# A change to a kernel

A Trainium2 kernel in raw Bass. Each change is traced through the code before it is run; then its result is given, and at the end why.

## The inputs

From the reference program:

~~~python
D_MODEL = 1024
BATCH = 1
SEQ = 128
DEPTH = 1
DEC_BATCH = 1
DEC_SEQ = 512
PAST_LEN = 256
GRID_W = 64
D_CONV = 512
CONV_K = 31
D_MLSTM = 512
N_HEADS = 4
HEAD_DIM = D_MLSTM // N_HEADS
CHUNK = 64
N_GROUPS = 4
EXPERTS_PER_GROUP = 4
N_EXPERTS = N_GROUPS * EXPERTS_PER_GROUP
TOP_K_IN_GROUP = 2
D_EXPERT = 256
N_ADA = 6
EPS = 1e-6
N_IN = 2 * D_CONV + 4 * D_MLSTM + 4 * N_HEADS + 2 * D_MODEL
kernel_name = 'hybrid_conv_mlstm_hmoe_diffusion_step'
_drawn_inputs = setup_inputs
def setup_inputs(seed: int = 0) -> dict:
    key = jax.random.key(seed)
    ks = jax.random.split(key, 32)
    nrm = lambda k, shape, s: jax.random.normal(k, shape, jnp.float32) * s
    D = D_MODEL
    f_bias = jnp.linspace(3.0, 6.0, N_HEADS, dtype=jnp.float32)
    gate_sel = jnp.array([0.0, 1.0], jnp.float32)[None, None, :, None]
    b_gates = nrm(ks[12], (DEPTH, 2, 2, N_HEADS), 0.1) + gate_sel * f_bias
    return {
        'x_prompt': nrm(ks[0], (BATCH, SEQ, D), 1.0),
        'x_sample': nrm(ks[1], (DEC_BATCH, DEC_SEQ, D), 1.0),
        'state_C': nrm(ks[2], (DEC_BATCH, DEPTH, 2, N_HEADS, HEAD_DIM, HEAD_DIM), 0.3),
        'state_n': nrm(ks[3], (DEC_BATCH, DEPTH, 2, N_HEADS, HEAD_DIM), 0.3),
        'state_m': nrm(ks[4], (DEC_BATCH, DEPTH, 2, N_HEADS), 0.5),
        'c': nrm(ks[5], (DEC_BATCH, D), 1.0),
        'c_ctx': nrm(ks[6], (D,), 1.0),
        'norm1_g': 1.0 + nrm(ks[7], (DEPTH, D), 0.05),
        'w_ada': nrm(ks[8], (DEPTH, D, N_ADA * D), 0.5 * D ** -0.5),
        'b_ada': nrm(ks[9], (DEPTH, N_ADA * D), 0.02),
        'w_in': nrm(ks[10], (DEPTH, D, N_IN), D ** -0.5),
        'b_in': nrm(ks[11], (DEPTH, N_IN), 0.02),
        'b_gates': b_gates,
        'w_dw': nrm(ks[13], (DEPTH, CONV_K, D_CONV), CONV_K ** -0.5),
        'b_dw': nrm(ks[14], (DEPTH, D_CONV), 0.02),
        'conv_ln_g': 1.0 + nrm(ks[15], (DEPTH, D_CONV), 0.05),
        'conv_ln_b': nrm(ks[16], (DEPTH, D_CONV), 0.02),
        'w_conv_out': nrm(ks[17], (DEPTH, D_CONV, D), D_CONV ** -0.5),
        'mlstm_hn_g': 1.0 + nrm(ks[18], (DEPTH, D_MLSTM), 0.05),
        'w_mlstm_out': nrm(ks[19], (DEPTH, D_MLSTM, D), D_MLSTM ** -0.5),
        'w_o': nrm(ks[20], (DEPTH, D, D), D ** -0.5),
        'norm2_g': 1.0 + nrm(ks[21], (DEPTH, D), 0.05),
        'w_rg': nrm(ks[22], (DEPTH, D, N_GROUPS), D ** -0.5),
        'b_rg': nrm(ks[23], (DEPTH, N_GROUPS), 0.01),
        'w_re': nrm(ks[24], (DEPTH, D, N_EXPERTS), D ** -0.5),
        'b_re': nrm(ks[25], (DEPTH, N_EXPERTS), 0.01),
        'w_e_gate': nrm(ks[26], (DEPTH, N_EXPERTS, D, D_EXPERT), D ** -0.5),
        'w_e_up': nrm(ks[27], (DEPTH, N_EXPERTS, D, D_EXPERT), D ** -0.5),
        'w_e_down': nrm(ks[28], (DEPTH, N_EXPERTS, D_EXPERT, D), D_EXPERT ** -0.5),
        'norm_final_g': 1.0 + nrm(ks[29], (D,), 0.05),
    }
def setup_inputs(seed=0):
    import zlib
    import numpy as np
    out = dict(_drawn_inputs(seed))
    spreads = {}
    factors = {'state_C': 8.0,
     'state_n': 8.0,
     'state_m': 8.0,
     'b_dw': 8.0,
     'conv_ln_g': 6.649,
     'conv_ln_b': 7.014,
     'mlstm_hn_g': 8.0,
     'norm2_g': 2.88,
     'b_rg': 8.0,
     'b_re': 7.197}
    for name, (base, spread) in spreads.items():
        noise = np.random.default_rng([zlib.crc32(name.encode()), seed]).standard_normal(out[name].shape)
        drawn = base * np.exp(spread * noise) if base else spread * noise
        out[name] = __import__('jax').numpy.asarray(drawn.astype(out[name].dtype))
    for name, factor in factors.items():
        out[name] = (out[name] * factor).astype(out[name].dtype)
    return out
~~~

## The kernel

This version passes the check below. Parts that the changes do not touch are left out, as marked.

~~~python
from contextlib import ExitStack
import concourse.bass as bass
from concourse import mybir
P = 128
D = 1024
KT = D // P
TP, TL = 128, 512
T = TP + TL
NT = T // P
HALF = T // 2
H, HD = 4, 128
DI = H * HD
# ... lines 13 to 21 left out
YW = UW - 2 * PADW
NE, GE, NG = 16, 4, 4
# ... lines 24 to 29 left out
NS = NB + NB % 2
FILL = (NS - NE) // 2
CH = 2048
RING = 4
NGRP, GRP = 4, 32
NRAW_ADA = 8
# ... lines 36 to 42 left out
MUL, ADD, SUB, MAX, MIN = ALU.mult, ALU.add, ALU.subtract, ALU.max, ALU.min
V_CTX, V_C, V_G1, V_BSH, V_BSC, V_BA, V_BGA, V_BQ, V_BK, V_BV, V_BO, V_BMA, V_BMB, V_BDW, V_LG, V_LB, V_HN, NV = (
    0, 8, 16, 24, 32, 40, 44, 48, 52, 56, 60, 64, 72, 80, 84, 88, 92, 96)
C_A, C_GA, C_Q, C_K, C_V, C_O, C_IF = 0, 512, 1024, 1536, 2048, 2560, 3072
# ... lines 47 to 71 left out
UNITS = units()
G0 = len(UNITS)
WCOL = {"a": C_A, "ga": C_GA, "q": C_Q, "k": C_K, "v": C_V, "o": C_O, "gma": C_MA, "gmb": C_MB}
ZKINDS = tuple(WCOL)
def psum_tiles():
    out, by_unit = [], []
    for kind, i in UNITS:
# ... lines 79 to 82 left out
            mine = [(kind, 2 * i), (kind, 2 * i + 1)]
            if kind == "v" and i == 0:
                mine = [("gate", 0)] + mine
# ... lines 86 to 92 stand in the diff
def halved(g):
    return sum(kind != "ada" for kind, _ in UNITS[:g + 1])
# ... lines 95 to 101 stand in the diff
def chunk_order(first):
    return [0, 1, 2, 3, 4] if first == 0 else [0, 4, 3, 2, 1]
def build(nc, a, out):
    top = ExitStack()
    block_stack = ExitStack()
    def sem(name):
        return top.enter_context(nc.semaphore(name))
    def keep(name, shape, dt=F32):
        return top.enter_context(nc.sbuf_tensor(name, shape, dt))
# ... lines 111 to 114 left out
    ident = keep("ident", [P, P])
    identb = keep("identb", [P, P], BF16)
    ones = keep("ones", [P, P])
    onesb = keep("onesb", [P, P], BF16)
    mask = keep("mask", [P, 2, P], BF16)
    vcol = keep("vcol", [P, NV])
    taps = keep("taps", [P, CK * CT])
    cs = keep("cs", [P, KT, GRP])
    pick = keep("pick", [P, GRP])
# ... lines 124 to 129 stand in the diff
    bqs = keep("bqs", [P, CT])
    lgs = keep("lgs", [P, CT])
    K = 1024
    spans = []
    def place(name, at, shape, dt=F32):
        with ExitStack() as s:
            if at:
                s.enter_context(nc.sbuf_tensor(f"gap_{name}", [P, int(at)], mybir.dt.uint8))
            t = s.enter_context(nc.sbuf_tensor(name, shape, dt))
        return t
    w_h = place("w_h", 138 * K, [P, RING, CH], F32R)
    w_l = place("w_l", 170 * K, [P, RING, CH], F32R)
    w_raw = place("w_raw", 170 * K, [P, RING, CH])
    w_more = place("w_more", 138 * K, [P, RING, CH])
    hh = place("hh", 0, [P, KT, T], F32R)
    hl = place("hl", 20 * K, [P, KT, T], F32R)
    qt = place("qt", 40 * K, [P, H, T])
    kt = place("kt", 50 * K, [P, H, T])
    ktok = place("ktok", 60 * K, [P, H, NT, HD])
    VT0 = 70 * K
    vtok = place("vtok", VT0, [P, H, NT, HD + 1])
    SG0 = 80 * K + 256
    sga = place("sga", SG0, [P, KT, T])
# ... lines 153 to 159 stand in the diff
    pt = place("pt", SM0 + 4352, [P, 2, P])
    kw = place("kw", SM0 + 5376, [P, 2, P])
    st = place("st", SM0 + 6400, [P, T])
    cn = place("cn", SM0 + 8960, [P, 2, HD + 1])
    inter = place("inter", SM0 + 8960 + 1056, [P, HD + 1])
    num = place("num", SM0 + 8960 + 1056 + 544, [P, NT, HD + 1])
    dn = place("dn", SM0 + 8960 + 1056 + 544 + 2592, [P, 3, NT])
    cn0 = place("cn0", SM0 + 13248, [P, 2, HD + 1])
    cout = place("cout", SM0 + 13248 + 1056, [P, HD + 1])
# ... lines 169 to 174 stand in the diff
    lsq = place("lsq", SM0 + 6144, [P, 2, YW])
    hsq = place("hsq", 50 * K, [P, H * NT, HD])
    hrs = place("hrs", SM0 + 12288, [P, 3, H * NT])
    junk = place("junk", SG0, [P, NT, D])
    x5 = place("x5", 40 * K, [P, NT, D])
# ... lines 180 to 182 left out
    wgh = place("wgh", 63 * K, [P, KT, P], F32R)
    wgl = place("wgl", 67 * K, [P, KT, P], F32R)
    xt = place("xt", SG0, [P, KT, T])
    sgt = place("sgt", 40 * K, [P, 2, T])
    at = place("at", 45 * K, [P, 2, T])
    vt = place("vt", SG0, [P, 2, T])
    gz = place("gz", SG0 + 5 * K, [P, 6, T])
# ... lines 190 to 246 left out
    psum = top.enter_context(nc.psum_tensor("psum", [P, 8, 512], F32))
    flat = psum[:, :, :].rearrange("p b n -> p (b n)")
    x_in = [sem(f"x_in{i}") for i in range(NT)]
    vec_in, gw_in, late_in = sem("vec_in"), sem("gw_in"), sem("late_in")
    c_in, lo_early = sem("c_in"), sem("lo_early")
    more_in = [sem(f"more_in{i}") for i in range(RING)]
    state_in = [sem(f"state_in{i}") for i in range(2)]
    raw_in = [sem(f"raw_in{i}") for i in range(RING)]
    consts = sem("consts")
    down_in = [sem(f"down_in{i}") for i in range(2)]
    hi_done = sem("hi_done")
# ... lines 258 to 260 left out
    z_done = sem("z_done")
    z_free = sem("z_free")
    act_step = sem("act_step")
    dve_step = sem("dve_step")
    pe_start, cols_done = sem("pe_start"), sem("cols_done")
    x_ss, x_inv, x_rstd, x_scaled = sem("x_ss"), sem("x_inv"), sem("x_rstd"), sem("x_scaled")
# ... lines 267 to 273 stand in the diff
    u_done = sem("u_done")
    turn_done, turn_free = sem("turn_done"), sem("turn_free")
# ... lines 276 to 287 left out
        sem(n) for n in ("hn_inv", "hn_rstd", "hn_scaled", "hn_pe", "hmt_done"))
    o_done = sem("o_done")
    conv_step, ln_pe, ln_cent, ln_sq, ln_inv, ln_rstd, ln_norm, ln_y = (
        sem(n) for n in ("conv_step", "ln_pe", "ln_cent", "ln_sq", "ln_inv", "ln_rstd", "ln_norm", "ln_y"))
# ... lines 292 to 301 left out
        sem(n) for n in ("h2_ss", "h2_inv", "h2_rstd", "h2_dve", "h2_pe", "h2_ev", "lg_done"))
# ... lines 303 to 310 left out
        sem(n) for n in ("gu_done", "sil_done", "act_done", "at_done", "a_hi", "a_lo"))
# ... lines 312 to 315 left out
        sem(n) for n in ("f_scaled", "f_both", "f_gated", "f_sum", "f_ss", "f_inv", "f_rstd", "f_out"))
# ... lines 317 to 337 left out
    def head_psum(h):
        at = (6, 4)[h % 2] * 512
# ... lines 340 to 380 left out
    def routing(dve, then):
# ... lines 382 to 399 left out
        then(dve.scalar_tensor_tensor(out=plane(10, GE), in0=plane(9, GE), scalar=NEG, in1=plane(7, GE), op0=MUL, op1=ADD))
# ... lines 401 to 412 left out
        incl, base, blk, place_in = r1[:, 10, 0:NE], r1[:, 10, NE:2 * NE], full(11), full(12)
# ... lines 414 to 420 left out
        then(dve.scalar_tensor_tensor(out=base, in0=base, scalar=float(NE - 1), in1=iota[:, 0:NE], op0=ADD, op1=SUB))
        wide = lambda ap: ap.unsqueeze(1).to_broadcast([P, NT, NE])
        then(dve.tensor_tensor(blk, q, wide(base), ADD))
        then(dve.scalar_tensor_tensor(out=blk, in0=q, scalar=0.0, in1=blk, op0=ALU.is_gt, op1=MUL))
        then(dve.tensor_tensor(blk, blk, wide(iota[:, 0:NE]), ADD))
        then(dve.scalar_tensor_tensor(out=place_in, in0=q, scalar=-float(CAP), in1=pos, op0=MUL, op1=ADD))
# ... lines 427 to 440 left out
        for i in range(2):
            ins = dve.tensor_tensor(ob[:, i, :, 1, :], obh[:, i, :, :], over(iota[:, 0:NT], NS), MUL)
# ... lines 443 to 445 left out
        then(dve.scalar_tensor_tensor(out=r1[:, 17, 0:NS], in0=r1[:, 16, NS:2 * NS], scalar=float(P), in1=r1[:, 16, 0:NS],
                                      op0=MUL, op1=ADD))
        dve.tensor_copy(slot_i[:, :], r1[:, 17, 0:NS]).then_inc(slots, 1)
        then(dve.scalar_tensor_tensor(out=pair_of(6), in0=pair_of(2), scalar=float(CAP), in1=pair_of(4), op0=MUL, op1=ADD))
# ... lines 450 to 476 left out
    def experts_pool(pool):
# ... lines 478 to 492 left out
        def body(j, ahead, last=False):
            for s in range(2):
# ... lines 495 to 500 left out
                pool.tensor_tensor(down_l[s][:, 0, :], down_raw[s][:, 0, :], down_h[:, s, :].bitcast(F32),
                                   SUB).then_inc(d_lo, 1)
# ... lines 503 to 514 left out
        for t in range(NT):
            for i, buf in enumerate((ya, yb)):
                pool.indirect_dma_start(out=buf[:, t, :], out_offset=None, in_=y_d,
                                        in_offset=bass.IndirectOffsetOnAxis(ap=row_i[:, t, i:i + 1], axis=0),
                                        bounds_check=NS * CAP - 1).then_inc(yg_in[t], 16)
# ... lines 520 to 525 stand in the diff
        for g in LOAD_ORDER:
            kind, i = UNITS[g]
            src = wsrc(kind, i)
            if RING <= g < NRAW_ADA:
                sp.dma_start(chunk(w_more, g % RING, src.shape[1]), src).then_inc(more_in[g % RING], 16)
                continue
# ... lines 532 to 537 stand in the diff
                             a["x_sample"][0, (n % (NT - 1)) * P:(n % (NT - 1) + 1) * P, :]).then_inc(y_st[n % 2], 16)
            if g >= NRAW_ADA + RING and UNITS[g - RING][0] == "ada":
                ada = UNITS[g - RING][1]
                sp.wait_ge(z_free, TILE_AT["ada", ada] + 1)
                for v in range(2):
                    sp.dma_start(mod_d[NGRP * v:NGRP * (v + 1), (ada - 8) * 256:(ada - 7) * 256],
                                 modrow[v:P:GRP, :]).then_inc(mod_st, 16)
        def gate_up(s, b, pick, first):
            for c, name in enumerate(("w_e_gate", "w_e_up")):
# ... lines 547 to 549 left out
                else:
                    sp.wait_ge(gu_done, b - 1)
                sp.dma_start(chunk(w_raw, slot, KT), pick(a[name], "(p k) n -> p k n")).then_inc(raw_in[slot], 16)
        def down_weights(s, b, pick, first):
            if not first:
                sp.wait_ge(e_used, b - 1)
            sp.dma_start(chunk(down_raw[s], 0, 2), pick(a["w_e_down"], "(k p) n -> p k n")).then_inc(down_in[s], 16)
# ... lines 557 to 561 left out
        def h2_store(t):
            sp.wait_ge(h2_dve, t + 1)
# ... lines 564 to 592 left out
    def _(pool):
# ... lines 594 to 612 left out
        pool.affine_select(out=mask[:, 1, :], in_=mask[:, 1, :], compare_op=ALU.is_ge, fill=NEG, base=0,
                           pattern=[[-1, P]], channel_multiplier=1).then_inc(consts, 1)
        for g in range(NRAW_ADA, LOW_BY_DVE[0]):
            if g == UNIT_AT["v", 0] - 1:
                pool.wait_ge(h_lo, KT)
                pool.memset(gz[0:64, 5, :], 1.0).then_inc(consts, 1)
                pool.wait_ge(consts, 15)
                pool.memset(gz[0:32, 5, 0:T:P], 0.0).then_inc(consts, 1)
                pool.memset(gz[32:64, 5, P - 1:T:P], 0.0).then_inc(consts, 1)
                pool.wait_ge(consts, 17)
            if UNITS[g][0] == "ada" or g in EARLY_LOW:
                continue
            pool.wait_ge(hi_done, halved(g))
            pool.tensor_tensor(w_l[:, g % RING, :], w_raw[:, g % RING, :], w_h[:, g % RING, :].bitcast(F32),
                               SUB).then_inc(lo_done, 1)
        experts_pool(pool)
    @block.tensor
    def _(pe):
        def turn(dst, src, n=P):
            return pe.transpose(dst, src, ident[0:n, 0:n])
        pe.wait_ge(consts, 2)
        pe.wait_ge(c_in, 32)
        turn(psum[:, 7, 128:144], vrow[0:16, :], 16).then_inc(pe_start, 1)
        pe.wait_ge(cs_done, 1)
        def turn_vectors():
# ... lines 638 to 643 stand in the diff
                n = 2 * t + q
# ... lines 645 to 663 stand in the diff
                pe.wait_ge(h_lo, k + 1)
                for x, (w, r) in enumerate(((wh(k), hh), (wh(k), hl), (wl(k), hh))):
                    for q in range(2):
                        mm = pe.matmul(psum[:, p + q, 0:HALF], w, r[:, k, q * HALF:(q + 1) * HALF],
                                       start=(k == 0 and x == 0), stop=(k == KT - 1 and x == 2))
                if hook:
                    hook(k)
# ... lines 671 to 676 stand in the diff
            if n:
                pe.wait_ge(turn_free, n)
            src = vt[:, h % 2, :] if kind == "v" else kt[:, h, :]
            for t in range(NT):
                mm = turn(flat[:, 4 * 512 + t * P:4 * 512 + (t + 1) * P], src[:, t * P:(t + 1) * P])
            mm.then_inc(turn_done, 1)
        def gates_turn():
            pe.wait_ge(gate_rows, 1)
            pe.wait_ge(turn_free, 2 * H)
# ... lines 686 to 688 left out
            for t in range(NT):
                turn(psum[:, 6, t * 64:(t + 1) * 64], gz[0:64, 3, t * P:(t + 1) * P], 64)
            for ci, (h, d) in enumerate(CHAINS):
                col = 64 + 32 * d + h
                mm = pe.matmul(psum[:, 7, ci * NT:(ci + 1) * NT], ident[64:128, col:col + 1].to_broadcast([64, P]),
                               gz[64:128, 4, (0 if d else P - 1):T:P], start=True, stop=True)
            mm.then_inc(gate_pe, 1)
        def exponents(ci):
# ... lines 697 to 706 stand in the diff
            if ci:
                pe.wait_ge(num_done, NT * ci)
# ... lines 709 to 750 left out
        def channel_sums(n):
            for c in range(CT):
                if n == 0:
                    pe.wait_ge(hmt_done, H)
                    pe.wait_ge(conv_step, CK * CT)
                    src = conv[:, accp(c), 0:YW]
                else:
                    pe.wait_ge(ln_sq, c + 1)
                    src = lsq[:, c % 2, :]
# ... lines 760 to 766 left out
        def low_ready(g):
            if g in LOW_BY_DVE:
                pe.wait_ge(lo_part, LOW_PARTS * (LOW_BY_DVE.index(g) + 1))
            elif g in EARLY_LOW:
                pe.wait_ge(lo_early, EARLY_LOW.index(g) + 1)
            elif g in LATE_LOW:
                pe.wait_ge(lo_late, LATE_LOW.index(g) + 1)
# ... lines 774 to 785 stand in the diff
                    rows = slice(GRP * (k % NGRP), GRP * (k % NGRP + 1))
                    mm = pe.matmul(psum[rows, p, 0:256], cs[:, k, :], raw[:, g % RING, k * 256:(k + 1) * 256],
                                   start=(k < NGRP), stop=(k >= KT - NGRP))
# ... lines 789 to 804 stand in the diff
            if kind == "v" and i == 0:
                pe.wait_ge(wg_lo, 4)
# ... lines 807 to 829 left out
        for half in range(2):
            g = UNIT_AT["wc", half]
            low_ready(g + 1)
            for m in range(4):
                for br in range(2):
# ... lines 835 to 841 left out
                    for k in range(4):
                        if half == 0 and m == 0:
                            pe.wait_ge(b_lo, 4 * br + k + 1)
                        cols = slice(k * 512 + m * P, k * 512 + (m + 1) * P)
# ... lines 846 to 859 left out
        def logits(t):
# ... lines 861 to 864 left out
            for k in range(KT):
                rows = slice(GRP * (k % NGRP), GRP * (k % NGRP + 1))
# ... lines 867 to 930 left out
        def down(s, b, first=False):
# ... lines 932 to 937 left out
            for q in range(2):
                cols = lambda w, j: w[:, j * D + q * 512:j * D + (q + 1) * 512]
# ... lines 940 to 944 left out
        def body(j, first, last):
            for s in range(2):
# ... lines 947 to 956 left out
                split_matmuls(pe, psum[:, s, :], [(xh[:, s, k, :], xl[:, s, k, :], both(wh, k), both(wl, k))
                                                  for k in range(KT)]).then_inc(gu_done, 1)
# ... lines 959 to 964 left out
    def _(act):
        def raw_hi(g):
            raw_landed(act, g)
# ... lines 968 to 974 stand in the diff
            act.dma_start(vrow[row:row + n, :], src.rearrange("(r p) -> r p", p=P)).then_inc(
                c_in if row in (V_CTX, V_C) else vec_in, 16)
        act.dma_start(drow[:, :], a["w_dw"][0].rearrange("k (c p) -> (k c) p", p=P)).then_inc(vec_in, 16)
        act.dma_start(wgr[:, :, :], a["w_in"][0, :, C_IF:C_MA].rearrange("(k p) n -> p k n", p=P)).then_inc(gw_in, 16)
# ... lines 979 to 981 left out
        for t in range(NT):
            act.wait_ge(x_in[t], 16)
            act.activation(junk[:, t, :], x5[:, t, :], ACT.Square, accum_out=rms[:, t:t + 1]).then_inc(x_ss, 1)
# ... lines 985 to 999 stand in the diff
                    act.activation(wgh[:, :, 64 * f + 32 * d:64 * f + 32 * d + H],
                                   wgr[:, :, 8 * d + 4 * f:8 * d + 4 * f + H], ACT.Copy).then_inc(wg_hi, 1)
        def input_turned(t):
            for q in range(2):
# ... lines 1004 to 1010 stand in the diff
                act.wait_ge(num_done, NT * (ci - 2) + 2)
            act.dma_start(cn0[:, ci % 2, 0:HD], a["state_C"][0, 0, d, h]).then_inc(state_in[ci % 2], 16)
            act.dma_start(cn0[:, ci % 2, HD:HD + 1], a["state_n"][0, 0, d, h].rearrange("(p o) -> p o", o=1)).then_inc(state_in[ci % 2], 16)
        def turned(kind, h):
            n = h if kind == "v" else H + h
            act.wait_ge(turn_done, n + 1)
            src = flat[:, 4 * 512:4 * 512 + T].rearrange("p (t n) -> p t n", t=NT)
            dst = vtok[:, h, :, 0:HD] if kind == "v" else ktok[:, h, :, :]
            act.activation(dst, src, ACT.Copy).then_inc(turn_free, 1)
        def gates():
            act.wait_ge(gate_abs, 1)
            act.activation(gz[0:64, 2, :], gz[0:64, 2, :], ACT.Exp, scale=-1.0).then_inc(act_step, 1)
            act.wait_ge(act_step, 1)
            act.activation(gz[0:64, 2, :], gz[0:64, 2, :], ACT.Ln, bias=1.0).then_inc(gate_ln, 1)
        def gates2():
            act.wait_ge(gate_max, 1)
            for d in range(2):
                act.dma_start(out["new_m"][0, 0, d].rearrange("(h o) -> h o", o=1),
                              mend[32 * d:32 * d + H, :]).then_inc(m_st, 16)
            act.activation(gz[64:128, 4, :], gz[0:64, 1, :], ACT.Exp)
            act.activation(gz[0:64, 3, :], gz[0:64, 3, :], ACT.Exp, scale=-1.0).then_inc(gate_rows, 1)
# ... lines 1032 to 1037 left out
        def high_part(g, part):
            cols = slice(part * (CH // 2), (part + 1) * (CH // 2))
# ... lines 1040 to 1049 left out
        def chain(ci):
# ... lines 1051 to 1053 left out
            def weights(i):
# ... lines 1055 to 1057 left out
                src = psum[:, 4, (c - 1) * P:c * P] if c else psum[:, 5, 0:P]
# ... lines 1059 to 1084 left out
        def evacuate(tile, kind, i):
# ... lines 1086 to 1098 left out
            if (kind, i) == ("gmb", 7):
                act.wait_ge(ln_y, CT)
                act.wait_ge(o_done, H)
                for c in range(CT):
                    act.wait_ge(h_free, c + 1)
                    act.activation(hh[:, c, 0:TP], conv[:, accp(c), 0:TP], ACT.Copy)
                    act.activation(hh[:, c, TP:T].rearrange("p (r w) -> p r w", w=GW), lat(accp(c), U1 - U0), ACT.Copy).then_inc(b_hi, 1)
                for h in range(H):
                    if CT + h < KT - 1:
                        act.wait_ge(h_free, CT + h + 1)
                    else:
                        act.wait_ge(z_done, tile + 1)
                    act.activation(hh[:, CT + h, :], hmt[:, h, :], ACT.Copy).then_inc(b_hi, 1)
            act.wait_ge(z_done, tile + 1)
            bias = lambda base: vcol[:, base + i:base + i + 1]
            def z(dst, func, base, **more):
                act.activation(halves(dst), pair(tile), func, bias=bias(base), **more).then_inc(z_free, 1)
            if kind == "ada":
                if 1 <= tile <= NRAW_ADA:
# ... lines 1118 to 1124 stand in the diff
                z(sgt[:, i % 2, :], ACT.Sigmoid, V_BGA)
            elif kind == "a":
                z(at[:, i % 2, :], ACT.Identity, V_BA)
            elif kind == "gate":
                act.wait_ge(h_lo, KT)
                act.wait_ge(gsum_done, 1)
                act.activation(halves(gz[0:64, 0, :]), pair(tile, slice(0, 64)), ACT.Identity, bias=gsum[:, 0:1])
                act.activation(halves(gz[0:64, 1, :]), pair(tile, slice(64, P)), ACT.Identity,
                               bias=gsum[:, 1:2]).then_inc(z_free, 1)
# ... lines 1134 to 1145 left out
            elif kind == "q":
                act.wait_ge(u_done, CT)
                act.activation(halves(qt[:, i, :]), pair(tile), ACT.Identity, bias=bqs[:, i:i + 1],
                               scale=QS).then_inc(z_free, 1)
# ... lines 1150 to 1154 left out
            elif kind == "o":
# ... lines 1156 to 1158 left out
                for h in ((), (0, 1), (2, 3), ())[i]:
                    act.wait_ge(hn_pe, h + 1)
                    act.activation(hmt[:, h, :], head_psum(h), ACT.Copy,
                                   scale=vcol[:, V_HN + h:V_HN + h + 1]).then_inc(hmt_done, 1)
                if i == 3:
                    act.activation(sga[:, :, :], sga[:, :, :], ACT.Sigmoid).then_inc(sga_done, 1)
            elif kind == "gmb":
                act.wait_ge(o_done, H)
# ... lines 1167 to 1173 left out
                if i == 3:
                    act.wait_ge(ln_inv, 1)
                    act.activation(lnr[:, :], lnr[:, :], ACT.Sqrt).then_inc(ln_rstd, 1)
                    for c in range(CT):
                        act.wait_ge(ln_norm, c + 1)
                        act.activation(conv[:, accp(c), 0:YW], conv[:, accp(c), 0:YW], ACT.Silu,
                                       bias=vcol[:, V_LB + c:V_LB + c + 1], scale=vcol[:, V_LG + c:V_LG + c + 1]).then_inc(ln_y, 1)
        for g, (kind, i) in enumerate(UNITS):
            if NRAW_ADA + 2 <= g + 2 < G0 and kind != "wm" and UNITS[g + 2][0] != "ada" and g + 2 not in LOW_BY_DVE:
                raw_hi(g + 2)
            for tile, k, n in TILES_OF[g]:
# ... lines 1185 to 1199 stand in the diff
                act.wait_ge(mrow_done, 1)
                act.dma_start(mod2_d.rearrange("v (p c) -> p v c", p=P), mrow[:, :, :]).then_inc(mod2_st, 16)
                act.wait_ge(mod2_st, 16)
                act.wait_ge(b_lo, 8)
                for j, dst in enumerate((bg1, bsh, bsc)):
# ... lines 1205 to 1208 left out
                act.dma_start(rb[:, 0:NG], a["b_rg"][0:1, :].to_broadcast([P, NG])).then_inc(late_in, 16)
                act.dma_start(rb[:, NG:20], a["b_re"][0:1, :].to_broadcast([P, NE])).then_inc(late_in, 16)
            if kind == "wc":
                for m in range(4 * i, 4 * i + 4):
                    act.wait_ge(m_sum, m + 1)
                    act.activation(mh[:, m, :], mrg[:, m % 2, 0, :], ACT.Copy).then_inc(m_hi, 1)
                if i == 1:
                    act.wait_ge(ab_done, 16)
                    for t in range(NT):
                        src = a["x_prompt"][0] if t == 0 else a["x_sample"][0, (t - 1) * P:t * P, :]
                        act.dma_start(x2[:, t, :], src).then_inc(x2_in, 16)
        def w_hi(s, j, c):
            if c == 2:
                act.wait_ge(down_in[s], 16 * j + 16)
                act.activation(down_h[:, s, :], down_raw[s][:, 0, :], ACT.Copy).then_inc(d_hi, 1)
# ... lines 1224 to 1243 left out
        for n in range(2):
            act.wait_ge(rt_x, n + 1)
            src = rexp[n]
# ... lines 1247 to 1314 left out
    def _(dve):
        steps = [0]
        def then(ins):
            steps[0] += 1
            ins.then_inc(dve_step, 1)
            dve.wait_ge(dve_step, steps[0])
        dve.memset(cs[:, :, :], 0.0).then_inc(zeroed, 1)
        dve.wait_ge(consts, 2)
        dve.tensor_reduce(pick[:, :], ident[:, :].rearrange("p (j v) -> p v j", j=NGRP), AX, ADD).then_inc(pick_done, 1)
# ... lines 1324 to 1332 left out
        for t in range(NT):
            dve.tensor_scalar(x5[:, t, :], x5[:, t, :], rms[:, 8 + t:9 + t], None, MUL).then_inc(x_scaled, 1)
        def early_low(n):
            g = EARLY_LOW[n]
            dve.wait_ge(hi_done, halved(g))
# ... lines 1338 to 1360 stand in the diff
        dve.wait_ge(wg_hi, 4)
        for d in range(2):
            for f in range(2):
                dst = slice(64 * f + 32 * d, 64 * f + 32 * d + H)
                dve.tensor_tensor(wgl[:, :, dst], wgr[:, :, 8 * d + 4 * f:8 * d + 4 * f + H],
                                  wgh[:, :, dst].bitcast(F32), SUB).then_inc(wg_lo, 1)
        def conv_input(c):
            dve.wait_ge(z_free, TILE_AT["a", c] + 1)
            dve.tensor_tensor(conv[:, c, U0:U0 + TP], at[:, c % 2, 0:TP], sgt[:, c % 2, 0:TP], MUL)
            dve.tensor_tensor(lat(c, U1), at[:, c % 2, TP:T].rearrange("p (r w) -> p r w", w=GW),
                              sgt[:, c % 2, TP:T].rearrange("p (r w) -> p r w", w=GW), MUL).then_inc(u_done, 1)
        taken, last_tap, left_psum = [0], [0] * CT, [0] * CT
        acc_psum = flat[:, 6 * 512:6 * 512 + YW]
        def conv_taps(*taps_of):
            for n in range(max(last - first for _, first, last in taps_of)):
                for c, first, last in taps_of:
# ... lines 1377 to 1379 left out
                    src = conv[:, c, k:k + YW]
# ... lines 1381 to 1383 left out
                    if k == 0:
                        if c:
                            dve.wait_ge(conv_step, left_psum[c - 1])
                        ins = dve.tensor_scalar(after, src, w, vcol[:, V_BDW + c:V_BDW + c + 1], MUL, ADD)
                    else:
                        dve.wait_ge(conv_step, last_tap[c])
                        ins = dve.scalar_tensor_tensor(out=after, in0=src, scalar=w, in1=before, op0=MUL, op1=ADD)
# ... lines 1391 to 1407 left out
        dve.wait_ge(z_free, TILE_AT["gate", 0] + 1)
# ... lines 1409 to 1413 left out
        dve.wait_ge(consts, 17)
        then(dve.scalar_tensor_tensor(out=gz[0:64, 1, :], in0=gz[0:64, 1, :], scalar=0.0, in1=gz[0:64, 2, :], op0=MIN,
                                      op1=SUB))
        fwd = lambda n, a0, a1: gz[0:32, n, a0:a1]
        bwd = lambda n, a0, a1: gz[32:64, n, a1 - 1:(a0 - 1 if a0 else None):-1]
        for dirn in (fwd, bwd):
            dve.tensor_tensor_scan(dirn(2, 0, T), dirn(5, 0, T), dirn(1, 0, T), 0.0, MUL, ADD)
            dve.tensor_tensor_scan(dirn(3, 0, TP), dirn(1, 0, TP), dirn(0, 0, TP), 0.0, ADD, MAX)
            start = m0[0:32, :] if dirn is fwd else m0[32:64, :]
            ins = dve.tensor_tensor_scan(dirn(3, TP, T), dirn(1, TP, T), dirn(0, TP, T), start, ADD, MAX)
# ... lines 1424 to 1437 stand in the diff
        turned = flat[:, 4 * 512:4 * 512 + T].rearrange("p (t n) -> p t n", t=NT)
        em = psum[:, 6, 0:NT * 64].rearrange("p (t n) -> p t n", t=NT)
        for d in range(2):
            cols = slice(4 * d, 4 * d + H)
            dve.tensor_copy(tokg[:, 0, :, cols], turned[:, :, 32 * d:32 * d + H])
            dve.tensor_copy(tokg[:, 1, :, cols], turned[:, :, 64 + 32 * d:64 + 32 * d + H])
# ... lines 1444 to 1451 left out
        def weigh(n):
# ... lines 1453 to 1459 left out
            ins = dve.tensor_tensor(pt[:, n % 2, :], st[:, c * P:(c + 1) * P], wt[:, n % 2, :], MUL)
            if i < NT - 1:
                ins = dve.tensor_scalar(kw[:, n % 2, :], ktok[:, h, c, :], wt[:, n % 2, last:last + 1], None, MUL)
            ins.then_inc(p_done, 1)
        def low_part(j, part):
            g = LOW_BY_DVE[j]
            cols = slice(part * (CH // LOW_PARTS), (part + 1) * (CH // LOW_PARTS))
# ... lines 1467 to 1472 left out
        for n in range(NSTEP):
# ... lines 1474 to 1492 left out
            else:
                dve.wait_ge(t_done, (NT - 1) * ci + i)
                ins = dve.tensor_tensor(num[:, c, :], psum[:, 6, 0:HD + 1], inter[:, :], ADD)
                if i < NT - 1:
                    before = cn0[:, ci % 2, :] if i == 1 else cn[:, i % 2, :]
                    ins = dve.scalar_tensor_tensor(out=cn[:, (i + 1) % 2, :], in0=before,
                                                   scalar=decay[:, ci, c:c + 1], in1=upd, op0=MUL, op1=ADD)
                ins.then_inc(num_done, 1)
            if i == NT - 1:
# ... lines 1502 to 1508 left out
                else:
                    for t in range(NT):
                        ins = dve.scalar_tensor_tensor(out=ktok[:, h, t, :], in0=num[:, t, 0:HD], scalar=dn[:, 2, t:t + 1],
# ... lines 1512 to 1535 left out
        two = lambda t: t.rearrange("p (q n) -> p q n", q=2)
# ... lines 1537 to 1592 left out
        def add_mixed(n):
            half, t = n // NT, n % NT
            v, cols = min(t, 1), slice(half * 512, (half + 1) * 512)
# ... lines 1596 to 1598 left out
            ins = dve.tensor_tensor(x2[:, t, cols], x2[:, t, cols], tmp[:, n % 2, :], ADD)
# ... lines 1600 to 1708 left out
~~~

## The check

Each version is built for the chip and then run in the instruction-level simulator with its race detector on. The run must end, and the outputs must be finite and agree with the reference within bounds. A version can fail by a data race, a semaphore race, a deadlock, NaN or inf, wrong values, a read of memory that it has not written, or a refusal by the build. The simulator fills memory that was never written with NaN and refuses most reads of bytes that still belong to an earlier tile.

## Change 1, to the kernel above

~~~diff
--- before.py
+++ after.py
@@ -86,7 +86,9 @@
         by_unit.append([(len(out) + n, *m) for n, m in enumerate(mine)])
         out += mine
     return out, by_unit
-INPUT_AT = {2: (0,), 3: (1, 2), 4: (3, 4)}
+INPUT_AT = {0: (0,), 1: (1, 2), 2: (3, 4)}
+SPLIT_H = {3: 0, 4: 1, 6: 2, 7: 3}
+FIRST = (NRAW_ADA, NRAW_ADA + 1)
 TILES, TILES_OF = psum_tiles()
 TILE_AT = {m: n for n, m in enumerate(TILES)}
 UNIT_AT = {m: n for n, m in enumerate(UNITS)}
@@ -95,7 +97,9 @@
 LOW_BY_DVE = tuple(UNIT_AT["gma", i] + 2 for i in range(4))
 LOW_PARTS = 4
 EARLY_LOW = (NRAW_ADA, NRAW_ADA + 1)
-LOAD_ORDER = (0, 1, 2, 3, 4, 5, 8, 6, 7) + tuple(range(9, G0))
+LOAD_ORDER = (0, 1, 2, 3, 4, 8, 5, 6, 7) + tuple(range(9, G0))
+def bank_of(tile):
+    return 2 * (tile % 2) + (4 if tile in FIRST else 0)
 def loads_of_slot(g):
     return g // RING + (g < RING)
 LATE_LOW = tuple(g for g in range(UNIT_AT["o", 0] + 1, G0) if UNITS[g][0] != "ada")
@@ -124,6 +128,7 @@
     modrow = keep("modrow", [P, 256])
     sh1 = keep("sh1", [P, KT, 2])
     sc1 = keep("sc1", [P, KT, 2])
+    mods = keep("mods", [P, NRAW_ADA, 4])
     gbias = keep("gbias", [64, 4])
     m0 = keep("m0", [64, 1])
     rms = keep("rms", [P, 32])
@@ -153,7 +158,7 @@
     CV0 = 100 * K + 256
     conv = place("conv", CV0, [P, 6, UW + 2])
     SM0 = 119 * K
-    rrow = place("rrow", SM0, [64, T])
+    rsplit = place("rsplit", SM0, [P, T], F32R)
     tokg = place("tokg", SM0 + 2560, [P, 3, NT, 8])
     decay = place("decay", SM0 + 3072, [P, 8, NT])
     wt = place("wt", SM0 + 3328, [P, 2, P])
@@ -169,6 +174,7 @@
     gsum = place("gsum", SM0 + 13248 + 1056 + 544, [64, 2])
     mprev = place("mprev", SM0 + 13248 + 1056 + 576, [64, NT])
     mend = place("mend", SM0 + 13248 + 1056 + 608, [64, 1])
+    stacked = place("stacked", SM0 + 15104, [P, 64], F32R)
     hf = place("hf", 134 * K, [P, NT, HD])
     lnm = place("lnm", SM0, [P, YW])
     lnr = place("lnr", SM0 + 3072, [P, YW])
@@ -267,7 +273,7 @@
     xt_turned, xt_free = sem("xt_turned"), sem("xt_free")
     zeroed, cs_done, pick_done = sem("zeroed"), sem("cs_done"), sem("pick_done")
     gate_in, wg_hi, wg_lo = sem("gate_in"), sem("wg_hi"), sem("wg_lo")
-    tiny_done = sem("tiny_done")
+    tiny_done, mods_in = sem("tiny_done"), sem("mods_in")
     mod_st = sem("mod_st")
     h_hi, h_lo = sem("h_hi"), sem("h_lo")
     h_mod = sem("h_mod")
@@ -520,6 +526,15 @@
     block = top.enter_context(nc.Block())
     @block.sync
     def _(sp):
+        def gate_inputs():
+            sp.wait_ge(consts, 6)
+            for d in range(2):
+                for f in range(2):
+                    rows = slice(32 * d, 32 * d + H)
+                    c = C_IF + 8 * d + 4 * f
+                    sp.dma_start(gbias[rows, 2 * f:2 * f + 1], a["b_in"][0, c:c + H].rearrange("(h o) -> h o", o=1)).then_inc(gate_in, 16)
+                    sp.dma_start(gbias[rows, 2 * f + 1:2 * f + 2], a["b_gates"][0, d, f].rearrange("(h o) -> h o", o=1)).then_inc(gate_in, 16)
+                sp.dma_start(m0[rows, :], a["state_m"][0, 0, d].rearrange("(h o) -> h o", o=1)).then_inc(gate_in, 16)
         for t in range(NT):
             src = a["x_prompt"][0] if t == 0 else a["x_sample"][0, (t - 1) * P:t * P, :]
             sp.dma_start(x5[:, t, :], src).then_inc(x_in[t], 16)
@@ -532,6 +547,8 @@
             if g >= NRAW_ADA:
                 chunk_used(sp, g - (NRAW_ADA if g < NRAW_ADA + RING else RING))
             sp.dma_start(chunk(w_raw, g % RING, src.shape[1]), src).then_inc(raw_in[g % RING], 16)
+            if g == NRAW_ADA + RING - 1:
+                gate_inputs()
             n = g - 2 * NRAW_ADA
             if 0 <= n < NS - NE:
                 sp.dma_start(y_d[(NE + n) * CAP:(NE + n + 1) * CAP, :],
@@ -638,6 +655,7 @@
             pe.wait_ge(vec_in, VEC_IN)
             turn(psum[:, 6, 128:128 + NV], vrow[:, :], NV)
             turn(psum[:, 6, 256:256 + CK * CT], drow[:, :], CK * CT).then_inc(pe_start, 1)
+            pe.wait_ge(pick_done, 1)
         def turn_input(t):
             pe.wait_ge(x_scaled, t + 1)
             for q in range(2):
@@ -645,19 +663,19 @@
                 if n >= 2:
                     pe.wait_ge(xt_free, n - 1)
                 for k in range(4):
-                    mm = turn(psum[:, 1 + 2 * (n % 2), k * P:(k + 1) * P], x5[:, t, (4 * q + k) * P:(4 * q + k + 1) * P])
+                    mm = turn(psum[:, 2 + n % 2, k * P:(k + 1) * P], x5[:, t, (4 * q + k) * P:(4 * q + k + 1) * P])
                 mm.then_inc(xt_turned, 1)
         def tiny(g):
             pe.wait_ge(z_free, g + 1)
             for j in range(2):
-                at = 4 * (g % 2) + 2 * j
-                mm = pe.matmul(psum[:, 4 + g // 2, at:at + 2], modrow[:, j * P:(j + 1) * P], pick[:, 0:2],
+                at = 256 + 2 * j
+                mm = pe.matmul(psum[:, g % 2, at:at + 2], modrow[:, j * P:(j + 1) * P], pick[:, 0:2],
                                start=True, stop=True)
             mm.then_inc(tiny_done, 1)
         def open_tile(tile):
-            if tile >= 2:
+            if tile >= 2 and tile - 2 not in FIRST:
                 pe.wait_ge(z_free, tile - 1)
-            return 2 * (tile % 2)
+            return bank_of(tile)
         def gemm(tile, wh, wl, hook=None):
             p = open_tile(tile)
             for k in range(KT):
@@ -671,6 +689,34 @@
                 if tile == len(TILES) - 1 and k < KT - 1:
                     mm.then_inc(h_free, 1)
             mm.then_inc(z_done, 1)
+        def first_high(k):
+            pe.wait_ge(h_lo, k + 1)
+            pe.wait_ge(hi_done, halved(NRAW_ADA))
+            for j, tile in enumerate(FIRST):
+                w = w_h[:, NRAW_ADA % RING, k * 256 + j * P:k * 256 + (j + 1) * P]
+                for r in (hh, hl):
+                    for q in range(2):
+                        pe.matmul(psum[:, bank_of(tile) + q, 0:HALF], w, r[:, k, q * HALF:(q + 1) * HALF],
+                                  start=(k == 0 and r is hh), stop=False)
+        def first_low(j, k):
+            w = w_l[:, NRAW_ADA % RING, k * 256 + j * P:k * 256 + (j + 1) * P]
+            for q in range(2):
+                mm = pe.matmul(psum[:, bank_of(FIRST[j]) + q, 0:HALF], w, hh[:, k, q * HALF:(q + 1) * HALF],
+                               start=False, stop=(k == KT - 1))
+            return mm
+        def first_tiles():
+            for k in range(3, KT - 2):
+                first_high(k)
+            pe.wait_ge(lo_early, 1)
+            for k in range(KT - 2):
+                for j in range(2):
+                    first_low(j, k)
+            for k in range(KT - 2, KT):
+                first_high(k)
+            for j in range(2):
+                for k in range(KT - 2, KT):
+                    mm = first_low(j, k)
+                mm.then_inc(z_done, 1)
         def turn_tokens(kind, h):
             pe.wait_ge(z_free, TILE_AT[kind, h] + 1)
             n = h if kind == "v" else H + h
@@ -697,10 +743,10 @@
             h, d = CHAINS[ci]
             if ci:
                 pe.wait_ge(w_done, NT * ci)
-            row = ident[0:64, 32 * d + h:32 * d + h + 1].to_broadcast([64, P])
-            pe.matmul(psum[:, 4, :], row, rrow[:, P:T], start=True, stop=False)
+            row = stacked[:, 32 * d + h:32 * d + h + 1].to_broadcast([P, P])
+            pe.matmul(psum[:, 4, :], row, rsplit[:, P:T], start=True, stop=False)
             pe.matmul(psum[:, 4, :], identb[:, :], mask[:, d:d + 1, :].to_broadcast([P, 4, P]), start=False, stop=True)
-            pe.matmul(psum[:, 5, 0:P], row, rrow[:, 0:P], start=True, stop=False)
+            pe.matmul(psum[:, 5, 0:P], row, rsplit[:, 0:P], start=True, stop=False)
             pe.matmul(psum[:, 5, 0:P], identb[:, :], mask[:, d, :], start=False, stop=True).then_inc(r_done, 1)
         def scores(ci):
             h, _ = CHAINS[ci]
@@ -774,12 +820,17 @@
             else:
                 pe.wait_ge(lo_done, halved(g) - len(EARLY_LOW))
         STEP_AT = (2, 3, 5, 6)
+        turn_vectors()
         for g, (kind, i) in enumerate(UNITS):
             if kind in ("wc", "wm", "wo"):
                 continue
             if kind == "ada":
                 tile = TILE_AT[kind, i]
                 p = open_tile(tile)
+                if g < NRAW_ADA:
+                    p = g % 2
+                    if g >= 2:
+                        pe.wait_ge(mods_in, g - 1)
                 raw_landed(pe, g)
                 raw = w_more if RING <= g < NRAW_ADA else w_raw
                 for k in range(KT):
@@ -789,16 +840,19 @@
                 mm.then_inc(z_done, 1)
                 if g >= NRAW_ADA:
                     continue
-                if g == 0:
-                    turn_vectors()
-                    pe.wait_ge(pick_done, 1)
-                else:
-                    tiny(g - 1)
                 for t in INPUT_AT.get(g, ()):
                     turn_input(t)
+                if g >= NRAW_ADA - 2:
+                    first_high(2 * (g - NRAW_ADA + 2))
+                tiny(g)
+                if g == NRAW_ADA - 2:
+                    first_high(1)
                 if g == NRAW_ADA - 1:
-                    tiny(g)
                     pe.wait_ge(xt_free, 2 * NT)
+                    pe.wait_ge(mods_in, NRAW_ADA)
+                continue
+            if g == NRAW_ADA:
+                first_tiles()
                 continue
             low_ready(g)
             hi, lo = w_h[:, g % RING, :], w_l[:, g % RING, :]
@@ -968,7 +1022,7 @@
             if g < NRAW_ADA + RING:
                 chunk_used(act, g - RING)
             act.activation(w_h[:, g % RING, :], w_raw[:, g % RING, :], ACT.Copy).then_inc(hi_done, 1)
-        pair = lambda tile, rows=slice(0, P): psum[rows, 2 * (tile % 2):2 * (tile % 2) + 2, 0:HALF]
+        pair = lambda tile, rows=slice(0, P): psum[rows, bank_of(tile):bank_of(tile) + 2, 0:HALF]
         halves = lambda ap: ap.rearrange("p (q n) -> p q n", q=2)
         for row, src in VROWS:
             n = src.shape[0] // P
@@ -985,15 +1039,8 @@
         act.wait_ge(cols_done, 1)
         act.wait_ge(x_inv, 1)
         act.activation(rms[:, 8:8 + NT], rms[:, 8:8 + NT], ACT.Sqrt).then_inc(x_rstd, 1)
-        def gate_inputs():
+        def gate_weights():
             act.wait_ge(consts, 6)
-            for d in range(2):
-                for f in range(2):
-                    rows = slice(32 * d, 32 * d + H)
-                    c = C_IF + 8 * d + 4 * f
-                    act.dma_start(gbias[rows, 2 * f:2 * f + 1], a["b_in"][0, c:c + H].rearrange("(h o) -> h o", o=1)).then_inc(gate_in, 16)
-                    act.dma_start(gbias[rows, 2 * f + 1:2 * f + 2], a["b_gates"][0, d, f].rearrange("(h o) -> h o", o=1)).then_inc(gate_in, 16)
-                act.dma_start(m0[rows, :], a["state_m"][0, 0, d].rearrange("(h o) -> h o", o=1)).then_inc(gate_in, 16)
             act.wait_ge(gw_in, 16)
             for d in range(2):
                 for f in range(2):
@@ -1004,7 +1051,7 @@
                 n = 2 * t + q
                 act.wait_ge(xt_turned, n + 1)
                 act.activation(xt[:, 4 * q:4 * q + 4, t * P:(t + 1) * P],
-                               psum[:, 1 + 2 * (n % 2), :].rearrange("p (k n) -> p k n", k=4), ACT.Copy).then_inc(xt_free, 1)
+                               psum[:, 2 + n % 2, :].rearrange("p (k n) -> p k n", k=4), ACT.Copy).then_inc(xt_free, 1)
         def load_state(ci):
             h, d = CHAINS[ci]
             if ci >= 2:
@@ -1118,7 +1165,8 @@
                     act.wait_ge(tiny_done, tile)
                 if i > NRAW_ADA:
                     act.wait_ge(mod_st, 32 * (i - NRAW_ADA))
-                act.activation(modrow[:, :], psum[:, 2 * (tile % 2), 0:256], ACT.Copy).then_inc(z_free, 1)
+                src = psum[:, tile % 2 if tile < NRAW_ADA else bank_of(tile), 0:256]
+                act.activation(modrow[:, :], src, ACT.Copy).then_inc(z_free, 1)
             elif kind == "ga":
                 if i >= 2:
                     act.wait_ge(u_done, i - 1)
@@ -1185,15 +1233,18 @@
                 evacuate(tile, k, n)
             for t in INPUT_AT.get(g, ()):
                 input_turned(t)
-            if g == NRAW_ADA - 2:
+            if g < NRAW_ADA:
+                act.wait_ge(tiny_done, g + 1)
+                act.activation(mods[:, g, :], psum[:, g % 2, 256:260], ACT.Copy).then_inc(mods_in, 1)
+            if g == NRAW_ADA - 3:
                 raw_hi(EARLY_LOW[0])
-            if NRAW_ADA // 2 <= g < NRAW_ADA:
-                for k in range(2 * g - NRAW_ADA, 2 * g - NRAW_ADA + 2):
+            if g in SPLIT_H:
+                for k in range(2 * SPLIT_H[g], 2 * SPLIT_H[g] + 2):
                     act.wait_ge(h_mod, k + 1)
                     act.activation(hh[:, k, :], xt[:, k, :], ACT.Copy).then_inc(h_hi, 1)
             if g == NRAW_ADA - 1:
                 raw_hi(EARLY_LOW[1])
-                gate_inputs()
+                gate_weights()
             if kind == "wc":
                 raw_hi(g + 3)
             if (kind, i) == ("wc", 0):
@@ -1338,23 +1389,24 @@
             dve.tensor_tensor(w_l[:, g % RING, :], w_raw[:, g % RING, :], w_h[:, g % RING, :].bitcast(F32),
                               SUB).then_inc(lo_early, 1)
         dve.wait_ge(xt_free, 2 * NT)
-        for k in range(KT):
-            if k == KT - 2:
+        for i in range(KT // 2):
+            if i == 3:
                 early_low(0)
-            if k % 2 == 0:
-                i, ks = k // 2, slice(k, k + 2)
-                dve.wait_ge(tiny_done, 2 * i + 2)
-                vec = lambda base: vcol[:, base + k:base + k + 2].unsqueeze(2).to_broadcast([P, 2, 2])
-                mods = psum[:, 4 + i, 0:8].rearrange("p (m k v) -> p m k v", m=2, k=2)
-                dve.tensor_tensor(sh1[:, ks, :], mods[:, 0, :, :], vec(V_BSH), ADD)
-                then(dve.tensor_tensor(sc1[:, ks, :], mods[:, 1, :, :], vec(V_BSC), ADD))
-                then(dve.scalar_tensor_tensor(out=sc1[:, ks, :], in0=sc1[:, ks, :], scalar=1.0, in1=vec(V_G1),
-                                              op0=ADD, op1=MUL))
-            for v, cols in ((0, slice(0, TP)), (1, slice(TP, T))):
-                ins = dve.tensor_scalar(xt[:, k, cols], xt[:, k, cols], sc1[:, k, v:v + 1], sh1[:, k, v:v + 1], MUL, ADD)
-            ins.then_inc(h_mod, 1)
-            dve.wait_ge(h_hi, k + 1)
-            dve.tensor_tensor(hl[:, k, :], xt[:, k, :], hh[:, k, :].bitcast(F32), SUB).then_inc(h_lo, 1)
+            ks = slice(2 * i, 2 * i + 2)
+            dve.wait_ge(mods_in, 2 * i + 2)
+            vec = lambda base: vcol[:, base + 2 * i:base + 2 * i + 2].unsqueeze(2).to_broadcast([P, 2, 2])
+            two = lambda n: mods[:, n, :].rearrange("p (k v) -> p k v", k=2)
+            dve.tensor_tensor(sh1[:, ks, :], two(2 * i), vec(V_BSH), ADD)
+            then(dve.tensor_tensor(sc1[:, ks, :], two(2 * i + 1), vec(V_BSC), ADD))
+            then(dve.scalar_tensor_tensor(out=sc1[:, ks, :], in0=sc1[:, ks, :], scalar=1.0, in1=vec(V_G1),
+                                          op0=ADD, op1=MUL))
+            for k in range(2 * i, 2 * i + 2):
+                for v, cols in ((0, slice(0, TP)), (1, slice(TP, T))):
+                    ins = dve.tensor_scalar(xt[:, k, cols], xt[:, k, cols], sc1[:, k, v:v + 1], sh1[:, k, v:v + 1], MUL, ADD)
+                ins.then_inc(h_mod, 1)
+            for k in range(2 * i, 2 * i + 2):
+                dve.wait_ge(h_hi, k + 1)
+                dve.tensor_tensor(hl[:, k, :], xt[:, k, :], hh[:, k, :].bitcast(F32), SUB).then_inc(h_lo, 1)
         early_low(1)
         dve.wait_ge(gate_in, GATE_IN)
         dve.tensor_tensor(gsum[:, :], gbias[:, 0:4:2], gbias[:, 1:4:2], ADD).then_inc(gsum_done, 1)
@@ -1424,14 +1476,17 @@
         then(ins)
         dve.tensor_tensor(gz[0:64, 4, :], gz[0:64, 0, :], gz[0:64, 2, :], SUB)
         dve.memset(mprev[:, :], 0.0)
-        then(dve.tensor_tensor(rrow[:, :], gz[0:64, 2, :], gz[0:64, 3, :], SUB))
+        dve.tensor_tensor(stacked[:, :], ident[:, 0:64], ident[:, 64:P], ADD)
+        then(dve.tensor_tensor(gz[0:64, 5, :], gz[0:64, 2, :], gz[0:64, 3, :], SUB))
+        then(dve.tensor_copy(rsplit[0:64, :], gz[0:64, 5, :]))
+        dve.tensor_tensor(rsplit[64:P, :], gz[0:64, 5, :], rsplit[0:64, :].bitcast(F32), SUB)
         dve.tensor_copy(mprev[0:32, 1:2], m0[0:32, :])
         dve.tensor_copy(mprev[32:64, NT - 1:NT], m0[32:64, :])
         dve.tensor_copy(mprev[0:32, 2:NT], gz[0:32, 3, 2 * P - 1:T - P:P])
         dve.tensor_copy(mprev[32:64, 1:NT - 1], gz[32:64, 3, 2 * P:T:P])
         dve.tensor_copy(mend[0:32, :], gz[0:32, 3, P - 1:P])
         then(dve.tensor_copy(mend[32:64, :], gz[32:64, 3, 0:1]))
-        dve.tensor_tensor(gz[0:64, 1, :].rearrange("p (t n) -> p t n", t=NT), rrow[:, :].rearrange("p (t n) -> p t n", t=NT),
+        dve.tensor_tensor(gz[0:64, 1, :].rearrange("p (t n) -> p t n", t=NT), gz[0:64, 5, :].rearrange("p (t n) -> p t n", t=NT),
                           mprev[:, :].unsqueeze(2).to_broadcast([64, NT, P]), ADD).then_inc(gate_max, 1)
         conv_taps((3, 0, PSUM_TAPS[3]))
         dve.wait_ge(gate_pe, 1)
~~~

### Trace

1. Hunks in order.
- `INPUT_AT` becomes units 0, 1, 2; `SPLIT_H` and `FIRST = (8, 9)` are new.
- `LOAD_ORDER` puts 8 before 5; `bank_of` sends tiles 8 and 9 to banks 4-5 and 6-7.
- `mods` [P, 8, 4] fp32 is kept; `rrow` becomes `rsplit` [P, T] F32R at SM0; `stacked` [P, 64] F32R sits at SM0+15104; semaphore `mods_in` is new.
- SP: the gate DMAs move here, after load 11.
- PE: `turn_vectors` moves before the loop; transposes use banks 2/3; `tiny` writes bank g%2 at 256:260; `first_high`/`first_low`/`first_tiles` are new; `exponents` uses the split operands; the first eight ada units use bank g%2.
- ACT: `pair` follows `bank_of`; `gate_weights`; transpose reads from 2/3; copies to `mods`; moved `raw_hi` and hh copies.
- DVE: modulation reads `mods`; `stacked`, gz plane 5 and `rsplit` are written.

2. Space. `rsplit` takes 640*4 = 2560 bytes per partition, and `tokg` starts at SM0+2560, so they touch without overlap. `mend` begins at SM0+14912 and takes 4 bytes; `stacked` runs 15104 to 15360, and SM0+15360 is 134K, where `hf` starts. `lsq` ends at or before 12288 (`hrs` starts there), so nothing printed meets `stacked`. `mods` adds 128 bytes. The kept total is not formed here.

3. Banks during the first eight ada units. Unit g writes columns 0:256 of bank g%2. Does unit 2 overwrite bank 0 while ACT reads it? `open_tile(2)` waits z_free 1 (modrow copy of tile 0), and `pe.wait_ge(mods_in, g - 1)` waits mods_in 1 (mods copy of unit 0). Unit 7 waits z_free 6 and mods_in 6. `tiny(g)` writes the same bank after `z_free, g + 1`, when its 0:256 data has been copied. Its `start=True` clears bits over the bank, as the Trainium skill's PSUM page says, but not data, and neither half accumulates. Closed.

4. modrow: evacuation of g+1 writes it while `tiny(g)` might read. ACT has already passed `act.wait_ge(tiny_done, g + 1)` in trip g. Closed.

5. Transposes: n = 0, 1 use banks 2, 3; n = 2 waits xt_free 1; n = 9 waits xt_free 8. Unit 0 gives t=0, unit 1 gives t=1,2, unit 2 gives t=3,4, on both PE and ACT. ACT evacuates the unit, performs `input_turned`, then awaits tiny; PE does ada, transposes, tiny. The sequences mate.

6. Does moving `turn_vectors` hang? It needs `vec_in`, filled by ACT DMAs issued before ACT's loop, and `pick_done`, which DVE raises after consts 2. pe_start still rises first from the c_in transpose, then here. Its bank 6 data is read before `cols_done`; ACT's Sqrt waits cols_done, DVE's x_scaled follows, and PE's `turn_input` waits that. So bank 6 is free long before `first_high` at unit 6.

7. The h pipeline, traced for a cycle.
- DVE waits xt_free 10, met at ACT unit 2. i=0 needs mods_in 2, giving h_mod 2; ACT unit 3 makes hh 0,1; h_lo 2.
- i=1 needs mods_in 4, incremented in ACT unit 3 before its SPLIT_H block; ACT unit 4 makes hh 2,3; h_lo 4.
- ACT unit 5 does `raw_hi(8)`, needing load 8 and unit 4 consumed. SP loads 8 after unit 0 is used; neither depends on later units. hi_done = 1 = `halved(8)`.
- i=2 needs mods_in 6 from unit 5; ACT unit 6 makes hh 4,5; h_lo 6.
- PE unit 6: `first_high(0)` needs h_lo 1 and hi_done 1; tiny(6); `first_high(1)`. PE unit 7: `first_high(2)` needs h_lo 3; tiny(7).
- i=3: `early_low(0)` needs hi_done 1; mods_in 8 precedes ACT's unit 7 hh copies of 6,7; h_lo 8. PE in `first_tiles` waits 4, 5, 6, lo_early 1, then 7, 8.
Every wait points to earlier work, so no cycle.

8. Accumulation of tiles 8 and 9: high parts k = 0, 1, 2 in the ada loop, 3..5, then 6, 7 in `first_tiles`; low parts 0..5, then 6, 7. Each product occurs once. `start` is true only for k=0 with hh, in four distinct banks 4..7; nothing else writes these banks meanwhile. The last low matmul of each j increments z_done to 9, then 10; PE matmuls complete in program order per the Trainium skill's TensorE page. The k*256 stride agrees with the chunk's 8*256 = 2048. That unit 8 holds exactly two tiles rests on `units()`, left out; `v` unit 0, the printed three-tile case, comes at 9 or later because Pool's `UNIT_AT["v", 0] - 1` trip lies at g >= 8.

9. Handover. Tile 10 opens bank 0, tile 11 bank 2, without z_free waits. PE has waited xt_free 10 and mods_in 8, so 0-3 are free. Tile 12 waits z_free 11. Banks 4-7 are next touched by DVE taps after z_free of an `a` tile and by PE turns after z_free of a k or v tile, later in ACT's order than tiles 8 and 9. No bank conflict is found.

10. Weight slots: w_l[0] aliases w_raw[0]; PE reads w_l after lo_early 1. w_h[0] aliases w_more slot 0 (unit 4), guarded by `chunk_used(act, 4)`. Slot 0 sees 0 then 8, so `raw_in[0]` ordering is kept despite the new order.

11. Gate DMAs: 2*(2*2+1) = 10 DMAs of 16 reach 160; SP first waits consts 6, as ACT did. DVE waits `gate_in, GATE_IN`, and SP's load 11 waits only on early units. The wgh copies keep their own consts 6 and gw_in waits.

12. DVE modulation: `two(2*i)` reads (k v) at 2j+v, as `tiny` writes. sc1 is protected by `then`; hl reads xt only after h_hi, which follows h_mod. Each mods row is written before mods_in.

13. Split exponents. Plane 5 held the scan mask; its readers are DVE scans before `then(ins)`, so overwriting is ordered. `then(gz5)`, `then(copy)`, then the low subtraction reads both landed. Both inputs start at partition 0, the output at 64: the two-input quadrant hazard concerns differing inputs only. Column 32d+h of `stacked` holds ones in rows 32d+h and 64+32d+h, so hi + lo is summed over 128 rows, all written. Could unwritten rows bring NaN? Plane 5 rows 0:64 come from the same subtraction that filled `rrow`. `gate_max` comes from a later DVE instruction, after `then(mend)`; PE waits gate_rows, which ACT raises after gate_max. Where PE first calls `exponents` is left out. Operands are both F32R, fp32 copies rounded as for hh/hl, and 1.0 is exact.

14. Weighing: no fault follows from the printed lines. The riskiest access is `first_high` writing banks 4-7 early while tiles 10 and 11 follow in banks 0-3; banks 0-3 are closed by `pe.wait_ge(xt_free, 2 * NT)` and `pe.wait_ge(mods_in, NRAW_ADA)`, and the vector reads of bank 6 through x_scaled. Residual risk is hidden placements near `stacked` and the F32R rounding. The forecast is a pass.

Verdict before the run: it passes the check (chance of passing: 85 in 100).

### Result

The version passed the check. It also gave the right result on a Trainium2 chip.

## Why change 1 passed

A near version failed with a data race:

~~~text
RaceCondition: Single-core race (core 0)
WRITE(wgh) without proper synchronization with prior op WRITE(wgh) which is Pool instruction #10, but this WRITE is only synchronized with Pool instructions through #7.
Prior Instruction I-406 :  PL Memset out=[dt.float32@wgh_set:[[1024, 128], [1, 1024]]] mode=Const constant=0  update:S[consts]++1
Current Instruction I-5050 : ACT Activation wait:S[gw_in]>=16 out=[dt.float32r@wgh_set:[[1024, 128], [128, 8], [1, 4]]] in=[dt.float32@wgr_set:[[128, 128], [16, 8], [1, 4]], 0, 1, 0] func=ActivationFunctionType.Copy  update:S[wg_hi]++1
~~~

From that version to this one:

~~~diff
--- before.py
+++ after.py
@@ -1041,4 +1041,5 @@
         act.activation(rms[:, 8:8 + NT], rms[:, 8:8 + NT], ACT.Sqrt).then_inc(x_rstd, 1)
         def gate_weights():
+            act.wait_ge(consts, 6)
             act.wait_ge(gw_in, 16)
             for d in range(2):
~~~

The change splits ACT's old `gate_inputs` in two. The DMAs go to SP with their own `sp.wait_ge(consts, 6)`. The copies into `wgh` stay on ACT as `gate_weights`, which keeps `act.wait_ge(consts, 6)` before `act.wait_ge(gw_in, 16)`. That kept line is where the near version broke.

Pool zeroes all of `wgh` with a memset that increments `consts`; ACT then overwrites some of its columns. `gw_in` counts the DMA that fills `wgr`, so it says nothing about that memset. SP's wait does not order ACT here.

The near version lacks exactly this one line. Its message names the pair: Pool's Memset of `wgh`, Pool instruction #10 with `S[consts]++1`, and ACT's Activation carrying only `S[gw_in]>=16`, synchronized with Pool through #7. With the line restored the run passed.

The rule comes from the message and the code: a second write to the same bytes from another engine needs a wait that covers the first write. The Trainium skill's overview says likewise that engines run in parallel and synchronize only through semaphores. In the near version a late memset could zero gate weights; that was not run on a chip.

The trace in hindsight. Step 11 decided this point: "The wgh copies keep their own consts 6 and gw_in waits." It is true, but names no Pool memset as the write being guarded, and step 14 ranked `first_high` riskiest instead.

Step 9 is loose but not contradicted by the printed lines; steps 3 to 5 recount correctly: n = 9 waits `xt_free` 8, and unit 7 waits `mods_in` 6. Ten gate DMAs give 160.

One clause of step 3 is false as worded: it says "neither half accumulates", but the ada half does, since `start=(k < NGRP)` makes the later four of its eight k add onto the first four. That sum is finished and copied out before `tiny(g)` clears the bits, so the step's conclusion holds. 

Steps 2, 8 and 13 rest partly on left-out lines: hidden placements, `units()` and the first call of `exponents`. The pass settles, for the simulator, the doubts over hidden placements and F32R; the chip run gave the right result too.

To carry over. When a block of waits and work is split between two engines, check that each half keeps the wait it needs, including one that orders a write after another engine's memset of the same buffer.
